# A change to a kernel

A Trainium2 kernel in Tile. Each change is traced through the code before it is run; then its result is given, and at the end why.

## The inputs

From the reference program:

~~~python
D_MODEL = 1024
BATCH = 1
SEQ = 1024
DEPTH = 1
DEC_BATCH = 8
DEC_SEQ = 4
PAST_LEN = 8192
PAGE_SIZE = 128
CONV_WIDTH = 3
W_CONV = D_MODEL
D_SG = D_MODEL
SG_CHUNK = 128
SG_GROUPS = 4
N_MEM = 256
MEM_HEADS = 4
MEM_HEAD_DIM = D_MODEL // MEM_HEADS
D_ATT = MEM_HEADS * MEM_HEAD_DIM
N_BRANCH = 3
D_FF = 2816
D_IN = 3 * W_CONV + 2 * D_SG + D_ATT + N_BRANCH * D_MODEL
EPS = 1e-6
kernel_name = "gated_branch_shortconv_sgu_memattn_convffn_step"
_first_inputs = setup_inputs
_narrow_inputs = setup_inputs
~~~

The reference program's inputs, by name, type and shape:

~~~text
x_prompt: float32 [1, 1024, 1024]
x_sample: float32 [8, 4, 1024]
mem_prompt: float32 [1, 256, 1024]
cache_conv_a: float32 [1, 8, 2, 1024]
cache_conv_ffn: float32 [1, 8, 2, 5632]
cache_mem_k: float32 [1, 8, 256, 4, 256]
cache_mem_v: float32 [1, 8, 256, 4, 256]
norm_mix_g: float32 [1, 1024]
w_in: float32 [1, 1024, 9216]
conv_a_w: float32 [1, 3, 1024]
sg_ln_g: float32 [1, 1024]
sg_w: float32 [1, 4, 128, 128]
sg_b: float32 [1, 4, 128]
norm_mem_g: float32 [1, 1024]
w_k: float32 [1, 1024, 1024]
w_v: float32 [1, 1024, 1024]
w_o: float32 [1, 1024, 1024]
norm_ffn_g: float32 [1, 1024]
w_up: float32 [1, 1024, 5632]
conv_f_w: float32 [1, 3, 5632]
conv_f_b: float32 [1, 5632]
w_down: float32 [1, 2816, 1024]
norm_final_g: float32 [1024]
~~~

## The kernel

This version passes the check below. Parts that the changes do not touch are left out, as marked.

~~~python
from collections import deque
from contextlib import ExitStack
import concourse.bass as bass
import concourse.tile as tile
from concourse import mybir
from concourse._compat import with_exitstack
from concourse.masks import make_identity
F32 = mybir.dt.float32
F32R = mybir.dt.float32r
AF = mybir.ActivationFunctionType
ALU = mybir.AluOpType
AX = mybir.AxisListType
P = 128
D = 1024
NP = 1024
NB, NS = 8, 4
T = NP + NB * NS
CH = 352
KT = 8
# ... lines 20 to 22 left out
EPS = 1e-6
SLOT = 1088
HB = 2 + NP + NB * 6
PIECES = [(c * CH + o, n) for c in range(3) for o, n in ((0, 128), (128, 128), (256, 96))]
class Slots:
    def __init__(self, pool, n, dtype, name):
        self.free = deque(
            pool.tile([P, SLOT], dtype, name=f"{name}{i}", tag=f"{name}{i}") for i in range(n)
        )
    def get(self):
        return self.free.popleft()
    def put(self, *tiles):
        self.free.extend(tiles)
def v3(t, a, b):
    return t[:, : a * b].rearrange("p (a b) -> p a b", b=b)
def f32(ap):
    return ap.bitcast(F32)
@with_exitstack
def layer_step(ctx: ExitStack, tc: tile.TileContext, I, O):
    nc = tc.nc
    mmul = nc.tensor.matmul
    x_p, x_s = I["x_prompt"][0], I["x_sample"].rearrange("b t d -> (b t) d")
    w_in, w_o, w_up, w_down = (I[n][0] for n in ("w_in", "w_o", "w_up", "w_down"))
    const = ctx.enter_context(tc.tile_pool(name="const", bufs=1))
    ring = ctx.enter_context(tc.tile_pool(name="ring", bufs=2))
    small = ctx.enter_context(tc.tile_pool(name="small", bufs=4))
    psm = ctx.enter_context(tc.tile_pool(name="psm", bufs=3, space=bass.MemoryType.PSUM))
    psa = ctx.enter_context(tc.tile_pool(name="psa", bufs=4, space=bass.MemoryType.PSUM))
    psc = ctx.enter_context(tc.tile_pool(name="psc", bufs=1, space=bass.MemoryType.PSUM))
    dram = ctx.enter_context(tc.tile_pool(name="dram", bufs=1, space=bass.MemoryType.DRAM))
    zhi = const.tile([P, KT, T], F32R, name="zhi")
    zlo = const.tile([P, KT, T], F32R, name="zlo")
    S = const.tile([P, KT, T], F32, name="S")
    ident = const.tile([P, P], F32, name="ident")
    ones = const.tile([P, P], F32, name="ones")
    fold = const.tile([P, 32], F32, name="fold")
    vec = const.tile([P, 224], F32, name="vec")
    hal_a = const.tile([P, 8, 16], F32, name="hal_a")
# ... lines 61 to 66 stand in the diff
    def col(i):
        return vec[:, i : i + 1]
    def bank(tag="aux"):
        pool = {"aux": psa, "mm": psm, "acc": psc}[tag]
        return pool.tile([P, 512], F32, name=tag, tag=tag)
    aux = deque()
    slots_left = [1]
    def weave():
        n = -(-len(aux) // slots_left[0])
# ... lines 76 to 79 left out
    def pace(n):
        slots_left[0] = n
    def drain():
        while aux:
            aux.popleft()()
    units = []
    def unit_cols(w, c0, k0=0, nk=KT, cols=P, hold=False):
        src = w[k0 * P : (k0 + nk) * P, c0 : c0 + cols]
        units.append((src.rearrange("(k p) c -> p k c", p=P), nk, cols, hold))
# ... lines 89 to 94 left out
    for n in ("w_k", "w_v"):
        for half in range(2):
            for k in range(0, KT, 2):
                unit_cols(I[n][0], half * 512, k0=k, nk=2, cols=512)
    for h in range(4):
        f0, f1 = 2 * h, 2 * h + 1
        seq = [("q", f0), ("q", f1)]
        for f in (f0, f1):
            seq += [("h", f), ("c", f), ("b", f)]
        for n in ("u", "gB", "gA", "gM"):
# ... lines 105 to 113 stand in the diff
            unit_cols(w_down, q * w, k0=j0, nk=nk, cols=w)
    for j in range(NJ):
        unit_cols(w_up, j * P)
        if j in DOWN:
            down_units(*DOWN[j])
        unit_cols(w_up, FF + j * P)
    for c in range(3):
        down_units(18, 4)
    state = {"loaded": 0, "split": 0, "used": 0}
    stage, split, kept = {}, {}, {}
    def load_unit():
        i = state["loaded"]
        if i < len(units):
            src, nk, cols, _ = units[i]
            t = ring.tile([P, nk, cols], F32, name="ws", tag="ws", bufs=3)
# ... lines 129 to 131 left out
    def split_unit():
        i = state["split"]
        if i < len(units):
            _, nk, cols, hold = units[i]
            t = stage.pop(i)
            if hold:
                kept[i] = rs.get(), rs.get()
                hi, lo = (v3(x, nk, cols) for x in kept[i])
            else:
                hi = ring.tile([P, nk, cols], F32R, name="wh", tag="wh", bufs=3)
                lo = ring.tile([P, nk, cols], F32R, name="wl", tag="wl", bufs=3)
            nc.scalar.copy(out=hi, in_=t)
            nc.vector.tensor_tensor(out=lo, in0=t, in1=f32(hi), op=ALU.subtract)
            split[i] = (hi, lo)
            state["split"] += 1
    def next_unit():
        i = state["used"]
        while state["split"] <= i:
            if state["loaded"] <= i:
                load_unit()
# ... lines 152 to 159 stand in the diff
    def three(ps, wh, wl, xh, xl, first, last):
        mmul(ps, lhsT=wh, rhs=xh, start=first, stop=False)
        mmul(ps, lhsT=wh, rhs=xl, start=False, stop=False)
        mmul(ps, lhsT=wl, rhs=xh, start=False, stop=last)
    def chunk(w, c, evac, early=None):
        wh, wl = w
        ps = bank("mm")[:, :CH]
        r = slice(c * CH, c * CH + CH)
        for k in range(KT):
            three(ps, wh[:, k, :], wl[:, k, :], zhi[:, k, r], zlo[:, k, r], k == 0, k == KT - 1)
            if k == 0 and early:
                early()
            if k == 3:
                weave()
        evac(c, r, ps)
        weave()
    def main(evac):
        w = next_unit()
        for c in range(3):
            chunk(w, c, evac, ahead if c == 0 else None)
    def rsqrt(ms, out, tmp, n):
# ... lines 181 to 191 stand in the diff
        t0, t1 = c * CH, min((c + 1) * CH, NP)
        segs = [(o[:, t0:t1], lambda k: hb[:, t0 + k : t1 + k])]
        if c == 2:
            hs = hb[:, 1026:HB].rearrange("p (b x) -> p b x", x=6)
            segs.append((o[:, NP:T].rearrange("p (b x) -> p b x", x=4), lambda k: hs[:, :, k : k + 4]))
        return segs
    def conv(c, hb, o, w0, step, first=True):
        for dst, src in segments(c, hb, o):
            if first:
                nc.vector.tensor_scalar_mul(dst, src(2), col(w0 + 2 * step))
# ... lines 202 to 237 left out
        nc.scalar.copy(out=r[: 18 * cnt, :P], in_=b[: 18 * cnt, :P])
        for dst, a, n in ((prompt, 0, 2 * cnt), (sample, 2 * cnt, 16 * cnt)):
# ... lines 240 to 243 left out
    with tc.manual_schedule():
        slots = ctx.enter_context(tc.tile_pool(name="slots", bufs=1))
        fs = Slots(slots, 8, F32, "fs")
        rs = Slots(slots, 9, F32R, "rs")
        tail_f = [slots.tile([P, 18, 4], F32, name=f"tail_f{i}") for i in range(4)]
        tail_f += [slots.tile([P, 18, 2], F32, name=f"tail_g{i}") for i in range(2)]
        held = {}
        def x_load(j):
            held[j] = fs.get()
            load_x(held[j], *PIECES[j])
# ... lines 254 to 260 stand in the diff
            a = I[name][0]
            a = a.rearrange("k (f c) -> (k f) c", c=P) if len(a.shape) == 2 else a.rearrange("(f c) -> f c", c=P)
            nc.scalar.dma_start(out=ra[at : at + n, :P], in_=a)
            at += n
        x_load(1)
        load_unit()
        x_load(2)
# ... lines 268 to 275 stand in the diff
        for base in (0, -4):
            nc.gpsimd.affine_select(
                out=fold.rearrange("p (b t) -> p b t", t=4),
# ... lines 279 to 281 left out
                base=base,
                pattern=[[-8, 8], [-1, 4]],
                channel_multiplier=1,
# ... lines 285 to 294 stand in the diff
            nc.scalar.activation(out=sq[:n, :D], in_=xt[:n, :D], func=AF.Square, accum_out=ss[:n])
            fs.put(sq)
            nc.vector.tensor_scalar(
                out=ms[:n], in0=ss[:n], scalar1=1.0 / D, scalar2=EPS, op0=ALU.mult, op1=ALU.add
            )
            rsqrt(ms, r, tmp, n)
# ... lines 301 to 307 stand in the diff
                f = 4 * half + i
                nc.tensor.transpose(bv[:, i, :], xt[:n, f * P : (f + 1) * P], ident[:n, :n])
            z = fs.get()
            zv = v3(z, 4, n)
            fr = slice(4 * half, 4 * half + 4)
            nc.vector.tensor_tensor(
                out=zv,
                in0=bv,
                in1=vec[:, g + 4 * half : g + 4 * half + 4].unsqueeze(2).to_broadcast([P, 4, n]),
# ... lines 317 to 341 stand in the diff
            def __getitem__(self, key):
                p, k, r = key
                if isinstance(k, slice):
                    return self.v[k.start // 4][p, :, r]
                return self.v[k // 4][p, k % 4, r]
        mh = [rs.get(), rs.get()]
        ml = [rs.get(), rs.get()]
        mhi, mlo = Two(mh), Two(ml)
        mem = []
        def mem_load():
            for i in range(2):
                mem.append(fs.get())
# ... lines 354 to 360 stand in the diff
        wt = rs.get()
        sgb = lng = None
        wtv = v3(wt, 4, 256)
        def prep_sg(g):
            def go():
                t = fs.get()
                nc.sync.dma_start(out=t[:, :P], in_=I["sg_w"][0, g])
                nc.gpsimd.affine_select(
                    out=t[:, :P], in_=t[:, :P], compare_op=ALU.is_ge, fill=0.0, base=0,
                    pattern=[[-1, P]], channel_multiplier=1,
                )
                sg["w", g] = t
            return go
        def prep_sg2(g):
# ... lines 375 to 392 left out
        def prep_sg3(g):
# ... lines 394 to 413 left out
        def prep_rows():
# ... lines 415 to 430 left out
            def go():
                b = bank()
                nc.tensor.transpose(b[:, : cnt * 16], t[0][: cnt * 16, :P], ident[: cnt * 16, : cnt * 16])
                nc.scalar.copy(out=dst[:, i0 : i0 + cnt, :], in_=b[:, : cnt * 16].rearrange("p (i r) -> p i r", r=16))
                fs.put(t[0])
            return [load, go]
        sg = {}
        def sgu_norm(j):
            t0, n = (j * P, P) if j < 8 else (NP, 32)
            def go_t(half):
                def go():
                    b = bank()
                    for i in range(4):
                        nc.tensor.transpose(b[:n, i * P : (i + 1) * P], S[:, 4 * half + i, t0 : t0 + n], ident)
                    if half == 0:
                        sg[j] = small.tile([P, 2, 6], F32, name="bn", tag="bn")
                    sg[j, half] = b
                    nc.vector.bn_stats(out=sg[j][:n, half, :], in_=b[:n, :])
                return go
            def go_n():
                mv = small.tile([P, 2], F32, name="mv", tag="mv")
                nc.vector.bn_aggr(out=mv[:n], in_=sg.pop(j)[:n])
                ms, r, tmp, neg = stat("ms"), stat("r"), stat("tmp"), stat("neg")
# ... lines 454 to 464 left out
                for half in range(2):
                    fr = slice(half * 512, (half + 1) * 512)
# ... lines 467 to 479 left out
        def sgu_mix(j, g):
            def go():
                p = sg["p", j, g // 2]
                b = bank()
                fr = slice(2 * g, 2 * g + 2)
                if j < 8:
                    n, t0, w = P, j * P, wtv[:, g, :]
                    bias = sgb[:, g * P : (g + 1) * P]
                else:
                    n, t0, w = 32, NP, wtsv[:32, g, :]
                    bias = sgb[:, 512 + g * 32 : 512 + (g + 1) * 32]
                bv = b[:, : 4 * n].rearrange("p (f x) -> p f x", f=2)
# ... lines 492 to 495 left out
                dst = S[:, fr, t0 : t0 + n]
# ... lines 497 to 500 left out
                if g % 2:
                    rs.put(sg.pop(("p", j, g // 2)))
            return go
        def sgu_done():
            rs.put(wt)
            fs.put(sgb, lng)
            sg["done"] = True
        sgu = []
        pend = []
        for j in range(9):
# ... lines 511 to 559 stand in the diff
            for f in range(8):
                w = next_unit()
                chunk(w, c, v_evac(f), ahead)
            if c < 2:
                drain()
        drain()
        kv = {}
        def turn_k(q):
            def go():
                b = bank()
                for i in range(2):
                    for mt in range(2):
                        f = 2 * q + i
                        nc.tensor.transpose(
                            b[:, i * 256 + mt * P : i * 256 + (mt + 1) * P], kv["w_k", mt][:, f * P : (f + 1) * P], ident
                        )
                t = fs.get()
                nc.scalar.copy(out=t[:, :512], in_=b)
                nc.scalar.dma_start(out=kT_d[2 * q : 2 * q + 2].rearrange("k p m -> p k m"), in_=v3(t, 2, NM))
                fs.put(t)
# ... lines 580 to 587 stand in the diff
            for mt in range(2):
                kv[name, mt] = fs.get()
            for half in range(2):
                hr = slice(half * 512, (half + 1) * 512)
                ps = [bank("mm"), bank("acc" if half else "mm")]
                for q in range(4):
                    wh, wl = next_unit()
                    for kk in range(2):
                        k = 2 * q + kk
                        for mt in range(2):
                            mr = slice(mt * P, (mt + 1) * P)
                            xh, xl = mhi[:, k, mr], mlo[:, k, mr]
                            first, last = k == 0, k == KT - 1
                            mmul(ps[mt], lhsT=xh, rhs=wh[:, kk, :], start=first, stop=False)
                            mmul(ps[mt], lhsT=xh, rhs=wl[:, kk, :], start=False, stop=False)
                            mmul(ps[mt], lhsT=xl, rhs=wh[:, kk, :], start=False, stop=last)
                        if kk == 0:
                            ahead()
                        weave()
                for mt in range(2):
                    t = kv[name, mt]
                    nc.scalar.copy(out=t[:, hr], in_=ps[mt])
                    if half:
                        nc.scalar.dma_start(out=dst[mt * P : (mt + 1) * P, :], in_=t[:, :D])
                        if name == "w_v":
# ... lines 613 to 619 stand in the diff
        pace(36)
        att = {}
        def att_items(h):
            qh, ql = att["q"]
# ... lines 624 to 626 left out
            def masked():
                qm = [rs.get(), rs.get()]
# ... lines 629 to 638 left out
                def go():
                    t = fs.get()
                    nc.sync.dma_start(
                        out=v3(t, 4, 256),
                        in_=src[2 * i : 2 * i + 2, :, h, :].rearrange("b (m p) d -> p (b m) d", p=P),
                    )
                    att["st", i] = t
                return go
            def turn(i, e):
# ... lines 648 to 664 left out
                def go():
                    t = att["st", i][:, e * 512 : (e + 1) * 512]
                    k = rs.get()
                    nc.scalar.copy(out=k[:, :512], in_=t)
                    nc.vector.tensor_tensor(out=k[:, 512:1024], in0=t, in1=f32(k[:, :512]), op=ALU.subtract)
                    att["k", 2 * i + e] = k
                    if e:
                        fs.put(att.pop(("st", i)))
# ... lines 673 to 745 left out
            def score(i):
                def go():
                    hi, lo = att["kv"]
# ... lines 749 to 788 left out
            def value(i):
                def go():
                    hi, lo = att["kv"]
# ... lines 792 to 814 left out
            for bb in range(8):
                items.append(parts(bb // 2, bb % 2))
                if bb:
                    items.append(against(bb - 1))
                if bb % 2 and bb // 2 + 2 < 4:
                    items.append(fetch(vc, bb // 2 + 2))
            items += [against(7), copied, kv_split, folded_o]
            items += [score(0), score(1), turn_p(0), score(2), turn_p(1), value(0), score(3), turn_p(2)]
# ... lines 823 to 863 stand in the diff
            def q_evac(f):
                dc = f % 2
                def go(c, r, ps):
                    nc.scalar.mul(out=qh[dc][:, r], in_=ps, mul=0.0625)
                    nc.vector.scalar_tensor_tensor(
                        out=ql[dc][:, r], in0=ps, scalar=0.0625, in1=f32(qh[dc][:, r]), op0=ALU.mult, op1=ALU.subtract
                    )
# ... lines 871 to 873 left out
                def go(c, r, ps):
                    nc.scalar.copy(out=hold["h", f][:, r], in_=ps)
# ... lines 876 to 879 left out
                def go(c, r, ps):
                    srcs = hb_parts(c, hb, ps)
                    hs = hf[:, r]
                    hsrc = [hs] if c < 2 else [
                        hs[:, : NP - 2 * CH], hs[:, NP - 2 * CH :].rearrange("p (b x) -> p b x", x=4)
                    ]
                    for (dst, src), hx in zip(srcs, hsrc):
                        nc.vector.tensor_tensor(out=dst, in0=src, in1=hx, op=ALU.mult)
                    conv(c, hb, hf, CA + f, 8)
                    if c == 2:
                        tails(hb, tail_a[f // 4], f % 4)
                        fs.put(hb)
                return go
            def b_evac(f):
                def go(c, r, ps):
                    t = hold["h", f]
                    nc.vector.tensor_tensor(out=t[:, r], in0=ps, in1=t[:, r], op=ALU.mult)
                return go
            def u_evac(f):
                def go(c, r, ps):
                    nc.vector.tensor_tensor(out=S[:, f, r], in0=ps, in1=S[:, f, r], op=ALU.mult)
# ... lines 901 to 906 left out
                def go(c, r, ps):
                    t = sig(ps)
                    nc.vector.tensor_tensor(out=S[:, f, r], in0=S[:, f, r], in1=t, op=ALU.mult)
                return go
            def add_evac(f, get, done):
                def go(c, r, ps):
# ... lines 913 to 918 left out
                    if done:
                        for half in range(2):
                            fr = slice(4 * half, 4 * half + 4)
# ... lines 922 to 925 left out
                        done(c)
                return go
            for i, (n, f) in enumerate(plan[h]):
                if i == 2:
                    att["q"] = (qh, ql)
                    att["f"] = f
                    items = att_items(h)
                    if h:
# ... lines 934 to 948 stand in the diff
                    ev = add_evac(f, lambda f=f: att["ym"][f % 2], wo_ready if f == 7 else None)
                else:
                    ev = {"q": q_evac, "h": h_evac, "c": c_evac, "b": b_evac, "u": u_evac, "gB": gB_evac}[n](f)
# ... lines 952 to 1000 stand in the diff
                else:
                    i = (f + c) % 3
                    sq = sqs[:, i * CH : (i + 1) * CH]
                    nc.scalar.activation(out=sq, in_=S[:, f, r], func=AF.Square)
                    eng = nc.gpsimd if f < 6 else nc.vector
                    eng.tensor_tensor(out=acc[:, r], in0=acc[:, r], in1=sq, op=ALU.add)
            return go
        pr = O["new_conv_a_prompt"][0, 0]
        sa = O["new_conv_a_sample"][0].rearrange("b k c -> (b k) c")
# ... lines 1010 to 1013 left out
        drain()
        for c in range(3):
            for f in range(4, 8):
                chunk(wo[f], c, wo_evac(f))
            drain()
# ... lines 1019 to 1025 left out
        def up_evac(j, half, hold):
# ... lines 1027 to 1035 left out
                def go():
                    a, s, (hi, lo) = hold["a"], hold["s"], act[j]
                    nc.vector.tensor_tensor(out=o[:, r], in0=o[:, r], in1=s[:, r], op=ALU.mult)
                    nc.vector.tensor_tensor(out=o[:, r], in0=o[:, r], in1=a[:, r], op=ALU.mult)
                    nc.scalar.copy(out=hi[:, r], in_=o[:, r])
                    nc.vector.tensor_tensor(out=lo[:, r], in0=o[:, r], in1=f32(hi[:, r]), op=ALU.subtract)
                    if last:
                        fs.put(s, a, o)
                return go
            def go(c, r, ps):
                for dst, src in hb_parts(c, hb, ps):
                    nc.scalar.copy(out=dst, in_=src)
                nc.scalar.activation(
                    out=o[:, r], in_=ps, func=AF.Identity, scale=col(CFW + 88 + i), bias=col(CFB + i)
                )
                conv(c, hb, o, CFW + i, 44, False)
                if c == 2:
                    tails(hb, tail_f[2 * half + j // 4 % 2 if j < 20 else 4 + half], j % 4)
                    fs.put(hb)
                if half:
# ... lines 1056 to 1065 stand in the diff
                three(ps, wh[:, k, fr], wl[:, k, fr], hi[:, r], lo[:, r], k == 0, k == nk - 1)
            f = q * (8 // nk) + fi
            nc.vector.tensor_tensor(out=S[:, f, r], in0=ps, in1=S[:, f, r], op=ALU.add)
        def down_group(j0, nk):
            for q in range(nk):
# ... lines 1071 to 1077 stand in the diff
            for j in range(j0, j0 + nk):
                rs.put(*act.pop(j))
        pf = O["new_conv_ffn_prompt"][0, 0]
        sf = O["new_conv_ffn_sample"][0].rearrange("b k c -> (b k) c")
# ... lines 1082 to 1104 stand in the diff
            aux.append(lambda i=20 + half * NJ, s=4 + half: tail_rows(tail_f[s], i, 2, pf, sf))
# ... lines 1106 to 1119 stand in the diff
                        ys[i] = fs.get()
                        sums[i] = small.tile([P, 2], F32, name="ss2", tag="ss2")
                    nc.scalar.activation(
                        out=ys[i][:n, half * 512 : (half + 1) * 512], in_=b[:n, :], func=AF.Square,
                        accum_out=sums[i][:n, half : half + 1],
                    )
                    if half:
                        nc.vector.tensor_tensor(
                            out=ms[:n, i : i + 1], in0=sums[i][:n, 0:1], in1=sums[i][:n, 1:2], op=ALU.add
                        )
                return go
            def scales(a, b):
                cols = slice(a, b)
                nc.vector.tensor_scalar(
                    out=ms[:, cols], in0=ms[:, cols], scalar1=1.0 / D, scalar2=EPS, op0=ALU.mult, op1=ALU.add
# ... lines 1135 to 1141 stand in the diff
                    nc.vector.scalar_tensor_tensor(
                        out=y, in0=b, scalar=ri, in1=gfin[:n, fr], op0=ALU.mult, op1=ALU.mult
                    )
# ... lines 1145 to 1182 stand in the diff
    "norm_ffn_g", "w_up", "conv_f_w", "conv_f_b", "w_down", "norm_final_g",
]
_OUTS = [
    ("y_prompt", (1, NP, D)),
    ("y_sample", (NB, NS, D)),
    ("new_conv_a_prompt", (1, 1, 2, D)),
# ... lines 1189 to 1195 left out
def kernel(**inputs):
# ... lines 1197 to 1200 left out
    arrays, I, O = {}, {}, {}
    for name in _INS:
        a = np.ascontiguousarray(inputs[name])
        arrays[f"in_{name}"] = a
        I[name] = nc.dram_tensor(f"in_{name}", a.shape, mybir.dt.from_np(a.dtype), kind="ExternalInput").ap()
    for name, shape in _OUTS:
        O[name] = nc.dram_tensor(f"out_{name}", shape, F32, kind="ExternalOutput").ap()
# ... lines 1208 to 1211 left out
~~~

## The check

Each version is built for the chip and then run in the instruction-level simulator with its race detector on. The run must end, and the outputs must be finite and agree with the reference within bounds. A version can fail by a data race, a semaphore race, a deadlock, NaN or inf, wrong values, a read of memory that it has not written, or a refusal by the build. The simulator fills memory that was never written with NaN and refuses most reads of bytes that still belong to an earlier tile. Tile gives a tile its slot at its first write; tiles of one tag take their slots in the order in which the code first writes them, while other ready work may be reordered; a deadlock over slots is found when the kernel is built.

## Change 1, to the kernel above

~~~diff
--- before.py
+++ after.py
@@ -61,6 +61,7 @@
     hal_f = const.tile([P, 44, 16], F32, name="hal_f")
     tail_a = [const.tile([P, 18, 4], F32, name=f"tail_a{i}") for i in range(2)]
     wtsv = const.tile([32, 4, 64], F32R, name="wts")
+    xT_d = dram.tile([3, P, KT, CH], F32, name="xT_d")
     kT_d = dram.tile([8, P, NM], F32, name="kT_d")
     v_d = dram.tile([2, P, D], F32, name="v_d")
     G_MIX, CA, G_FFN, G_MEM, CFB, CFW = 0, 8, 32, 40, 48, 92
@@ -105,9 +106,12 @@
             seq += [(n, f0), (n, f1)]
         plan.append(seq)
         for n, f in seq:
+            if (n, f) == ("gM", 7):
+                for x in range(4, 8):
+                    unit_cols(w_o, x * P, hold=True)
             unit_cols(w_in, COLS[n] + f * P)
-    for f in (4, 5, 6, 7, 0, 1, 2, 3):
-        unit_cols(w_o, f * P, hold=f > 3)
+    for f in range(4):
+        unit_cols(w_o, f * P)
     def down_units(j0, nk):
         w = 1024 // nk
         for q in range(D // w):
@@ -152,8 +156,8 @@
             split_unit()
         state["used"] += 1
         return split.pop(i)
-    def ahead():
-        while state["split"] < min(state["used"] + 2, state["loaded"]):
+    def ahead(n=2):
+        while state["split"] < min(state["used"] + n, state["loaded"]):
             split_unit()
         while state["loaded"] < min(state["used"] + 4, len(units)):
             load_unit()
@@ -181,11 +185,47 @@
         nc.scalar.activation(out=out[:n], in_=ms[:n], func=AF.Sqrt)
         nc.vector.reciprocal(out=out[:n], in_=out[:n])
         nc.vector.tensor_tensor(out=tmp[:n], in0=out[:n], in1=out[:n], op=ALU.mult)
-        nc.vector.tensor_tensor(out=tmp[:n], in0=tmp[:n], in1=ms[:n], op=ALU.mult)
-        nc.vector.tensor_scalar(
-            out=tmp[:n], in0=tmp[:n], scalar1=-0.5, scalar2=1.5, op0=ALU.mult, op1=ALU.add
+        nc.vector.scalar_tensor_tensor(
+            out=tmp[:n], in0=tmp[:n], scalar=-0.5, in1=ms[:n], op0=ALU.mult, op1=ALU.mult
         )
-        nc.vector.tensor_tensor(out=out[:n], in0=out[:n], in1=tmp[:n], op=ALU.mult)
+        nc.vector.scalar_tensor_tensor(
+            out=out[:n], in0=tmp[:n], scalar=1.5, in1=out[:n], op0=ALU.add, op1=ALU.mult
+        )
+    def column_norm(c, g, sums, lo_eng, done=None):
+        r = slice(c * CH, (c + 1) * CH)
+        ms, t, y = (small.tile([P, 3], F32, name=n, tag=n, bufs=2) for n in ("ms3", "tmp3", "y3"))
+        tmp = fs.get()
+        rows = []
+        def total():
+            sums(ms)
+            nc.vector.tensor_scalar(out=ms, in0=ms, scalar1=1.0 / D, scalar2=EPS, op0=ALU.mult, op1=ALU.add)
+            rsqrt(ms, y, t, P)
+        def spread():
+            b = bank()
+            for i in range(3):
+                n = PIECES[3 * c + i][1]
+                mmul(
+                    b[:, i * P : i * P + n], lhsT=y[:n, i : i + 1].to_broadcast([n, P]), rhs=ident[:n, :n],
+                    start=True, stop=True,
+                )
+            rows.append(b)
+        def scale(f):
+            def go():
+                z = tmp[:, (f % 3) * CH : (f % 3 + 1) * CH]
+                nc.vector.scalar_tensor_tensor(
+                    out=z, in0=S[:, f, r], scalar=col(g + f), in1=rows[0][:, :CH], op0=ALU.mult, op1=ALU.mult
+                )
+                nc.scalar.copy(out=zhi[:, f, r], in_=z)
+                lo_eng(f).tensor_tensor(out=zlo[:, f, r], in0=z, in1=f32(zhi[:, f, r]), op=ALU.subtract)
+                if f == 7:
+                    fs.put(tmp)
+                    if done:
+                        done()
+            return go
+        nc.gpsimd.memset(ms, 1.0)
+        return total, spread, [scale(f) for f in range(8)]
+    def either(f):
+        return nc.gpsimd if f % 2 else nc.vector
     def stat(name):
         return small.tile([P, 1], F32, name=name, tag=name)
     def segments(c, hb, o):
@@ -254,7 +294,7 @@
         one = small.tile([P, 1], F32, name="one", tag="one", bufs=1)
         nc.gpsimd.memset(one, 1.0)
         nc.scalar.activation(out=one, in_=one, func=AF.Sqrt)
-        ra, rb = fs.get(), fs.get()
+        ra = fs.get()
         x_load(0)
         at = 0
         for name, n in (("norm_mix_g", 8), ("conv_a_w", 24), ("norm_ffn_g", 8), ("norm_mem_g", 8), ("conv_f_b", 44)):
@@ -268,8 +308,8 @@
         load_unit()
         load_unit()
         cfw = I["conv_f_w"][0].rearrange("k (f c) -> (k f) c", c=P)
-        nc.scalar.dma_start(out=rb[:66, :P], in_=cfw[:66])
-        nc.scalar.dma_start(out=rb[:66, P : 2 * P], in_=cfw[66:])
+        nc.scalar.dma_start(out=ra[:66, P : 2 * P], in_=cfw[:66])
+        nc.scalar.dma_start(out=ra[:66, 2 * P : 3 * P], in_=cfw[66:])
         make_identity(nc, ident)
         nc.gpsimd.memset(ones, 1.0)
         nc.gpsimd.memset(fold, 0.0)
@@ -285,10 +325,10 @@
             )
         def late_consts():
             b = bank()
-            nc.tensor.transpose(b[:, 0:66], rb[:66, :P], ident[:66, :66])
-            nc.tensor.transpose(b[:, 66:132], rb[:66, P : 2 * P], ident[:66, :66])
+            nc.tensor.transpose(b[:, 0:66], ra[:66, P : 2 * P], ident[:66, :66])
+            nc.tensor.transpose(b[:, 66:132], ra[:66, 2 * P : 3 * P], ident[:66, :66])
             nc.vector.tensor_copy(out=vec[:, 92:224], in_=b[:, :132])
-            fs.put(rb)
+            fs.put(ra)
         def norm_scale(xt, n, eng):
             sq = fs.get()
             ss, ms, r, tmp = stat("ss"), stat("ms"), stat("r"), stat("tmp")
@@ -301,7 +341,7 @@
             eng.tensor_scalar(
                 out=xt[:n, :D], in0=xt[:n, :D], scalar1=r[:n], scalar2=1.0, op0=ALU.mult, op1=ALU.mult
             )
-        def norm_half(xt, n, half, g, hi, lo, t0, eng=nc.gpsimd):
+        def norm_half(xt, n, half, g, hi, lo, t0):
             b = bank()
             bv = b[:, : 4 * n].rearrange("p (f t) -> p f t", t=n)
             for i in range(4):
@@ -317,25 +357,40 @@
                 op=ALU.mult,
             )
             nc.scalar.copy(out=hi[:, fr, t0 : t0 + n], in_=zv)
-            def rest():
-                eng.tensor_tensor(
-                    out=lo[:, fr, t0 : t0 + n], in0=zv, in1=f32(hi[:, fr, t0 : t0 + n]), op=ALU.subtract
-                )
-                fs.put(z)
-            return rest
-        def x_scale(j, eng):
-            return lambda: norm_scale(held[j], PIECES[j][1], eng)
-        def x_half(j, half, eng=nc.gpsimd, later=None):
-            def go():
-                t0, n = PIECES[j]
-                rest = norm_half(held[j], n, half, G_MIX, zhi, zlo, t0, eng)
-                if half:
-                    fs.put(held.pop(j))
-                if later is None:
-                    rest()
-                else:
-                    later.append(rest)
-            return go
+            nc.gpsimd.tensor_tensor(
+                out=lo[:, fr, t0 : t0 + n], in0=zv, in1=f32(hi[:, fr, t0 : t0 + n]), op=ALU.subtract
+            )
+            fs.put(z)
+        def x_prep(c, copy):
+            js = range(3 * c, 3 * c + 3)
+            ss = small.tile([P, 3], F32, name="ssx", tag="ssx", bufs=2)
+            free = slice(2 * CH, 2 * CH + 256)
+            def square(i):
+                def go():
+                    n = PIECES[js[i]][1]
+                    nc.scalar.activation(
+                        out=S[:n, 0:4, free], in_=v3(held[js[i]], 4, 256)[:n], func=AF.Square,
+                        accum_out=ss[:n, i : i + 1],
+                    )
+                return go
+            def sums(ms):
+                for i, n in ((slice(0, 2), P), (slice(2, 3), CH - 256)):
+                    nc.vector.tensor_copy(out=ms[:n, i], in_=ss[:n, i])
+            def turn(f):
+                def go():
+                    b = bank()
+                    at = 0
+                    for j in js:
+                        n = PIECES[j][1]
+                        nc.tensor.transpose(b[:, at : at + n], held[j][:n, f * P : (f + 1) * P], ident[:n, :n])
+                        at += n
+                    copy(out=S[:, f, c * CH : (c + 1) * CH], in_=b[:, :CH])
+                    if f == 7:
+                        for j in js:
+                            fs.put(held.pop(j))
+                        nc.scalar.dma_start(out=xT_d[c], in_=S[:, :, c * CH : (c + 1) * CH])
+                return go
+            return [square(i) for i in range(3)], [turn(f) for f in range(8)], sums
         class Two:
             def __init__(self, ts):
                 self.v = [v3(t, 4, NM) for t in ts]
@@ -354,7 +409,7 @@
                 nc.sync.dma_start(out=mem[i][:, :D], in_=I["mem_prompt"][0, i * P : (i + 1) * P, :])
         def mem_half(i, half):
             def go():
-                norm_half(mem[i], P, half, G_MEM, mhi, mlo, i * P)()
+                norm_half(mem[i], P, half, G_MEM, mhi, mlo, i * P)
                 if half:
                     fs.put(mem[i])
             return go
@@ -511,49 +566,55 @@
             a = sgu_norm(j)
             sgu += a[:2] + pend[:2] + [a[2]] + pend[2:]
             pend = [sgu_mix(j, g) for g in range(4)]
-        sgu += pend + [sgu_done]
+        sgu += [lambda: None] * 3 + pend + [sgu_done]
         def v_evac(f):
             def go(c, r, ps):
                 nc.scalar.copy(out=S[:, f, r], in_=ps)
             return go
-        x_scale(0, nc.vector)()
+        squares, turns, sums = x_prep(0, nc.scalar.copy)
+        total, spread, scales = column_norm(0, G_MIX, sums, either)
+        for go in squares:
+            go()
         b = bank()
         nc.tensor.transpose(b[:, 0:92], ra[:92, :P], ident[:92, :92])
         nc.vector.tensor_copy(out=vec[:, :92], in_=b[:, :92])
-        fs.put(ra)
-        x_scale(1, nc.gpsimd)()
-        x_scale(2, nc.gpsimd)()
-        rest = []
-        x_half(0, 0, nc.vector, rest)()
-        x_half(1, 0, nc.vector, rest)()
-        rest[0]()
-        x_half(2, 0, nc.gpsimd, rest)()
-        rest[1]()
-        rest[2]()
-        split_unit()
-        x_half(0, 1, nc.vector, rest)()
-        x_half(1, 1, nc.vector, rest)()
-        rest[3]()
-        x_half(2, 1, nc.gpsimd, rest)()
-        rest[4]()
-        rest[5]()
+        turns[0]()
+        turns[1]()
+        total()
+        turns[2]()
+        spread()
+        for f in range(8):
+            scales[f]()
+            if f + 3 < 8:
+                turns[f + 3]()
+            if f == 1:
+                split_unit()
         for j in range(3, 6):
             x_load(j)
         cf = I["cache_conv_ffn"][0].rearrange("b k c -> (b k) c")
         ca = I["cache_conv_a"][0].rearrange("b k c -> (b k) c")
         hals = [prep_hal(ca, 0, 8, hal_a)] + [prep_hal(cf, i, min(8, 44 - i), hal_f) for i in range(0, 44, 8)]
         todo = [[], [], []]
-        todo[0] = [x_scale(3, nc.gpsimd), x_scale(4, nc.gpsimd), x_half(3, 0), x_half(3, 1), x_scale(5, nc.gpsimd)]
-        todo[0] += [mem_load, x_half(4, 0), x_half(4, 1), late_consts, x_half(5, 0), x_half(5, 1)]
-        todo[0].insert(4, lambda: x_load(6))
-        todo[0] += [lambda: x_load(7), lambda: x_load(8), x_scale(6, nc.gpsimd)]
-        todo[1] = [x_scale(7, nc.gpsimd), x_half(6, 0), x_half(6, 1), x_scale(8, nc.gpsimd)]
-        todo[1] += [x_half(7, 0), x_half(7, 1), prep_rows, prep_sg(0), x_half(8, 0), prep_sg(1), x_half(8, 1)]
-        for g in range(4):
-            todo[1] += [prep_sg2(g)] + ([prep_sg(g + 2)] if g < 2 else []) + [prep_sg3(g)]
-        todo[2] = [lambda i=i: norm_scale(mem[i], P, nc.gpsimd) for i in range(2)]
-        todo[2] += sgu[:2] + [mem_half(0, 0), mem_half(0, 1)] + sgu[2:4] + [mem_half(1, 0), mem_half(1, 1)] + sgu[4:18]
-        sgu = sgu[18:]
+        for c in (1, 2):
+            squares, turns, sums = x_prep(c, nc.scalar.copy)
+            def start(c=c, sums=sums, later=todo[c - 1]):
+                total, spread, scales = column_norm(c, G_MIX, sums, either)
+                total()
+                aux.extend([lambda: None, spread, scales[0]])
+                for f in range(1, 8):
+                    aux.append(scales[f])
+                aux.extend(then[c])
+            todo[c - 1] += squares + [turns[0], turns[1], start] + turns[2:]
+        then = {
+            1: [late_consts] + [lambda j=j: x_load(j) for j in range(6, 9)],
+            2: [mem_load],
+        }
+        todo[1][3:3] = [prep_rows, prep_sg(0), prep_sg(1)]
+        todo[1] += [prep_sg2(0), prep_sg2(1), prep_sg3(0), prep_sg(2), prep_sg3(1), prep_sg(3)]
+        todo[1] += [prep_sg2(2), prep_sg2(3), prep_sg3(2), prep_sg3(3)]
+        todo[2] = [lambda i=i: norm_scale(mem[i], P, nc.gpsimd) for i in range(2)] + sgu[:3]
+        todo[2] += [mem_half(0, 0), mem_half(0, 1), sgu[3], mem_half(1, 0), mem_half(1, 1)] + sgu[4:14]
+        sgu = sgu[14:]
         for c in range(3):
             aux.extend(todo[c])
             pace(16)
@@ -580,8 +641,8 @@
                 if q == 3:
                     fs.put(kv.pop(("w_k", 0)), kv.pop(("w_k", 1)))
             return go
-        aux.extend([hals[0][0]] + sgu[:12] + [hals[0][1]] + sgu[12:24])
-        sgu = sgu[24:]
+        aux.extend([hals[0][0]] + sgu[:10] + [hals[0][1]] + sgu[10:20])
+        sgu = sgu[20:]
         pace(32)
         for name, out in (("w_k", "new_mem_k"), ("w_v", "new_mem_v")):
             dst = O[out][0, 0].rearrange("m h d -> m (h d)")
@@ -613,7 +674,7 @@
                             nc.scalar.dma_start(out=v_d[mt], in_=t[:, :D])
                             fs.put(kv.pop((name, mt)))
                 if name == "w_k":
-                    aux.extend([turn_k(2 * half), turn_k(2 * half + 1)])
+                    aux.extend([lambda: None, turn_k(2 * half), turn_k(2 * half + 1)])
         drain()
         rs.put(*mh, *ml)
         aux.extend(sgu)
@@ -823,41 +884,16 @@
             items += [value(1), turn_p(3), value(2), value(3)]
             return items
         wo = {}
-        turned = [0, 0, 0]
         def wo_take(f):
             def go():
                 wo[f] = next_unit()
                 ahead()
             return go
-        def start_wo():
-            for j in range(5):
-                x_load(j)
-        def turn_x(j, half):
-            def go():
-                t0, n = PIECES[j]
-                if j not in held:
-                    x_load(j)
-                b = bank()
-                bv = b[:, : 4 * n].rearrange("p (f t) -> p f t", t=n)
-                for i in range(4):
-                    f = 4 * half + i
-                    nc.tensor.transpose(bv[:, i, :], held[j][:n, f * P : (f + 1) * P], ident[:n, :n])
-                nc.scalar.copy(out=S[:, 4 * half : 4 * half + 4, t0 : t0 + n], in_=bv)
-                turned[j // 3] += 1
-                if half:
-                    fs.put(held.pop(j))
-                    if j + 5 < 9:
-                        x_load(j + 5)
-            return go
         def wo_ready(c):
-            if c == 0:
-                for f in (4, 5, 6, 7):
-                    aux.append(wo_take(f))
-            for i in range(3):
-                aux.extend([turn_x(3 * c + i, 0), turn_x(3 * c + i, 1)])
-            if c == 2:
-                aux.extendleft([lambda: None] * 2)
-            pace(4 if c < 2 else 6)
+            def x_back():
+                nc.scalar.dma_start(out=S[:, :, c * CH : (c + 1) * CH], in_=xT_d[c])
+            aux.extend([lambda: None] * 2 + [x_back])
+            pace(3)
         for h in range(4):
             qh, ql = [rs.get(), rs.get()], [rs.get(), rs.get()]
             hold = {}
@@ -934,15 +970,17 @@
                         aux.extend(x[0] for x in hals[2 * h - 1 : 2 * h + 1])
                         items[10:10] = [x[1] for x in hals[2 * h - 1 : 2 * h + 1]]
                     aux.extend(items)
-                    pace(68)
+                    pace(62)
                 if n == "u" and h == 0:
                     while not sg.get("done"):
                         aux.popleft()()
-                if n == "gM" and f % 2 == 0:
+                if n == "gM":
                     drain()
-                    rs.put(*qh, *ql)
-                    if h == 3:
-                        start_wo()
+                    if f % 2 == 0:
+                        rs.put(*qh, *ql)
+                    if f == 6:
+                        aux.extend(wo_take(x) for x in range(4, 8))
+                        pace(5)
                 if n == "gA":
                     ev = add_evac(f, lambda f=f: hold["h", f], None)
                 elif n == "gM":
@@ -952,49 +990,20 @@
                 main(ev)
         acc, sqs = fs.get(), fs.get()
         def norm2(c):
-            r = slice(c * CH, (c + 1) * CH)
-            tmp = fs.get()
-            ms, t, y = (small.tile([P, 3], F32, name=n, tag=n, bufs=2) for n in ("ms3", "tmp3", "y3"))
-            rows = []
-            def total():
+            def sums(ms):
                 b = bank()
                 for i in range(3):
                     t0, n = PIECES[3 * c + i]
                     mmul(b[:n, i : i + 1], lhsT=acc[:, t0 : t0 + n], rhs=ones[:, 0:1], start=True, stop=True)
                 for i, n in ((slice(0, 2), P), (slice(2, 3), CH - 256)):
-                    nc.vector.tensor_scalar(
-                        out=ms[:n, i], in0=b[:n, i], scalar1=1.0 / D, scalar2=EPS, op0=ALU.mult, op1=ALU.add
-                    )
-                rsqrt(ms, y, t, P)
-            def spread():
-                b = bank()
-                for i in range(3):
-                    n = PIECES[3 * c + i][1]
-                    mmul(
-                        b[:, i * P : i * P + n], lhsT=y[:n, i : i + 1].to_broadcast([n, P]), rhs=ident[:n, :n],
-                        start=True, stop=True,
-                    )
-                rows.append(b)
-            def scale(f):
-                def go():
-                    z = tmp[:, (f % 3) * CH : (f % 3 + 1) * CH]
-                    nc.vector.scalar_tensor_tensor(
-                        out=z, in0=S[:, f, r], scalar=col(G_FFN + f), in1=rows[0][:, :CH], op0=ALU.mult, op1=ALU.mult
-                    )
-                    nc.scalar.copy(out=zhi[:, f, r], in_=z)
-                    eng = nc.gpsimd if f % 2 else nc.vector
-                    eng.tensor_tensor(out=zlo[:, f, r], in0=z, in1=f32(zhi[:, f, r]), op=ALU.subtract)
-                    if f == 7:
-                        fs.put(tmp)
-                        if c == 2:
-                            fs.put(acc, sqs)
-                return go
-            nc.gpsimd.memset(ms[96:, 2:3], 1.0)
-            return [lambda: None, total, lambda: None, spread] + [scale(f) for f in range(8)]
+                    nc.vector.tensor_copy(out=ms[:n, i], in_=b[:n, i])
+            total, spread, scales = column_norm(
+                c, G_FFN, sums, either, (lambda: fs.put(acc, sqs)) if c == 2 else None
+            )
+            no = lambda: None
+            return [no, no, total, no, no, no, spread] + scales
         def wo_evac(f):
             def go(c, r, ps):
-                while turned[c] < 6:
-                    aux.popleft()()
                 nc.vector.tensor_tensor(out=S[:, f, r], in0=ps, in1=S[:, f, r], op=ALU.add)
                 if f == 0:
                     nc.scalar.activation(out=acc[:, r], in_=S[:, f, r], func=AF.Square)
@@ -1056,10 +1065,9 @@
                     nc.scalar.activation(out=hold["s"][:, r], in_=o[:, r], func=AF.Sigmoid)
                     aux.append(gate(r, c == 2))
             return go
-        def down(w, q, j0, nk, fi, c):
+        def down(w, q, j0, nk, fi, r):
             wh, wl = w
-            ps = bank("mm")[:, :CH]
-            r = slice(c * CH, (c + 1) * CH)
+            ps = bank("mm")[:, : r.stop - r.start]
             for k in range(nk):
                 hi, lo = act[j0 + k]
                 fr = slice(fi * P, (fi + 1) * P)
@@ -1071,7 +1079,7 @@
                 w = next_unit()
                 for fi in range(8 // nk):
                     for c in range(3):
-                        down(w, q, j0, nk, fi, c)
+                        down(w, q, j0, nk, fi, slice(c * CH, (c + 1) * CH))
                         if fi == 0 and c == 0:
                             ahead()
                         weave()
@@ -1082,23 +1090,27 @@
         for j in range(NJ):
             hold = {}
             if j == 0:
-                wa, ea = next_unit(), up_evac(0, 0, hold)
-                ahead()
-                wg, eg = next_unit(), up_evac(0, 1, hold)
-                for c in range(2):
-                    chunk(wa, c, ea)
-                    if c == 1:
-                        drain()
-                    chunk(wg, c, eg)
-                chunk(wa, 2, ea)
-                chunk(wg, 2, eg, ahead)
+                hold1 = {}
+                first = []
+                for x, half, hd in ((0, 0, hold), (0, 1, hold), (1, 0, hold1)):
+                    first.append((next_unit(), up_evac(x, half, hd)))
+                    for c in range(2):
+                        chunk(first[-1][0], c, first[-1][1], (lambda: ahead(3 - len(first))) if c == 0 else None)
+                drain()
+                for i, (w, ev) in enumerate(first):
+                    chunk(w, 2, ev, (lambda: ahead(i)) if i else None)
             else:
                 for half in range(2):
+                    if j == 1:
+                        hold = hold1
+                        if half == 0:
+                            continue
                     main(up_evac(j, half, hold))
                     if j in DOWN and half == 0:
                         down_group(*DOWN[j])
-            pace(1)
             if j % 4 == 3:
+                aux.extend([lambda: None] * 2)
+                pace(3)
                 for half in range(2):
                     aux.append(lambda i=j - 3 + half * NJ, s=2 * half + j // 4 % 2: tail_rows(tail_f[s], i, 4, pf, sf))
         for half in range(2):
@@ -1106,14 +1118,15 @@
         gfin = fs.get()
         nc.sync.dma_start(out=gfin[:, :D], in_=I["norm_final_g"].partition_broadcast(P))
         nc.scalar.activation(out=one, in_=one, func=AF.Sqrt)
-        def finish(c):
+        def finish(a0, a1, end):
+            rows = [(t, min(P, NP - t)) if t < NP else (t, T - NP) for t in range(a0, a1, P)]
             banks, ys, sums = {}, {}, {}
-            ms, r, tmp = (small.tile([P, 3], F32, name=n, tag=n, bufs=2) for n in ("ms3", "tmp3", "y3"))
+            ms, r, tmp = (small.tile([P, 4], F32, name=n, tag=n, bufs=2) for n in ("ms4", "tmp4", "y4"))
             nc.gpsimd.memset(ms, 1.0)
             def turn(i, half):
                 def go():
-                    t0, n = PIECES[3 * c + i]
-                    b = banks[i, half] = bank("mm" if c == 2 and half else "aux")
+                    t0, n = rows[i]
+                    b = banks[i, half] = bank("mm" if end and half else "aux")
                     for k in range(4):
                         nc.tensor.transpose(b[:n, k * P : (k + 1) * P], S[:, 4 * half + k, t0 : t0 + n], ident)
                     if i not in ys:
@@ -1135,7 +1148,7 @@
                 )
                 rsqrt(ms[:, cols], r[:, cols], tmp[:, cols], P)
             def out(i, half, dve):
-                t0, n = PIECES[3 * c + i]
+                t0, n = rows[i]
                 fr = slice(half * 512, (half + 1) * 512)
                 y, b, ri = ys[i][:n, fr], banks.pop((i, half))[:n, :], r[:n, i : i + 1]
                 if dve:
@@ -1145,38 +1158,39 @@
                 else:
                     nc.scalar.activation(out=y, in_=b, func=AF.Copy, scale=ri)
                     nc.gpsimd.tensor_tensor(out=y, in0=y, in1=gfin[:n, fr], op=ALU.mult)
-                m = min(n, NP - t0)
-                nc.sync.dma_start(out=O["y_prompt"][0, t0 : t0 + m, fr], in_=y[:m])
-                if m < n:
-                    nc.sync.dma_start(out=O["y_sample"].rearrange("b t d -> (b t) d")[:, fr], in_=y[m:n])
+                dst = O["y_prompt"][0, t0 : t0 + n] if t0 < NP else O["y_sample"].rearrange("b t d -> (b t) d")
+                (nc.sync if dve else nc.scalar).dma_start(out=dst[:, fr], in_=y)
                 if half:
                     fs.put(ys.pop(i))
-            return turn, scales, out
+            return len(rows), turn, scales, out
+        ends = ((0, 384), (640, T), (384, 640))
         pace(4)
-        for c in range(3):
-            turn, scales, out = finish(c)
+        for a0, a1 in ends:
+            end = a0 == 384
+            n, turn, scales, out = finish(a0, a1, end)
             for q in range(4):
                 w = next_unit()
                 for fi in range(2):
-                    down(w, q, 18, 4, fi, c)
+                    down(w, q, 18, 4, fi, slice(a0, a1))
                     if fi == 0:
                         ahead()
                     weave()
-                if c == 2 and q == 1:
-                    aux.extend(turn(i, 0) for i in range(3))
+                if end and q == 1:
+                    aux.extend(turn(i, 0) for i in range(n))
                     pace(4)
-            if c < 2:
-                for i in range(3):
+            if not end:
+                for i in range(n):
                     aux.extend([turn(i, 0), turn(i, 1)])
                     aux.append(lambda i=i, scales=scales: scales(i, i + 1))
                     aux.append(lambda i=i, out=out: (out(i, 0, True), out(i, 1, True)))
                 pace(8)
         drain()
-        for i in range(3):
+        for i in range(2):
             turn(i, 1)()
-        scales(0, 3)
-        for i, half, dve in ((0, 0, True), (0, 1, False), (1, 0, True), (1, 1, False), (2, 0, True), (2, 1, True)):
-            out(i, half, dve)
+        scales(0, 2)
+        for i in range(2):
+            out(i, 0, True)
+            out(i, 1, i == 1)
 _INS = [
     "x_prompt", "x_sample", "mem_prompt", "cache_conv_a", "cache_conv_ffn", "cache_mem_k", "cache_mem_v",
     "norm_mix_g", "w_in", "conv_a_w", "sg_ln_g", "sg_w", "sg_b", "norm_mem_g", "w_k", "w_v", "w_o",
~~~

### Trace

1. Hunks in diff order.
   - `xT_d` is a new DRAM tile [3,128,8,352].
   - The four held `w_o` units move in front of ("gM",7).
   - `ahead(n)` gets a parameter.
   - `rsqrt` is fused, and `column_norm` is added (tags ms3/tmp3/y3, one `fs` slot, one aux bank).
   - `rb` folds into `ra`.
   - `x_prep` replaces the row normalisation: S holds x transposed, with scratch in S columns 704:960.
   - The `todo` and `sgu` splits shift.
   - `x_back` reloads x from `xT_d`, replacing `turn_x`; the `turned` guard goes.
   - `pace(62)` and earlier `wo_take` calls are set.
   - `norm2` uses `column_norm`.
   - `down` takes a slice.
   - The first three up units run their chunks 0 and 1 before any chunk 2.
   - `finish` covers ranges 0:384, 640:1056 and 384:640.

2. Arithmetic of `rsqrt`: tmp = out², then (tmp·−0.5)·ms, then (tmp+1.5)·out. This is the same Newton step. In `column_norm` the `rsqrt(ms, y, t, P)` call reads all 128 rows; `memset(ms, 1.0)` writes them first, and `sums` overwrites 128, 128 and 96 rows. No unwritten row is read.

3. `spread`: stationary y[:n,i] broadcast [n,128] times ident[:n,:n] gives y[t] on each partition, at columns 0, 128 and 256..351, inside one bank. Each matmul has start=True. The Trainium skill's PSUM page says such a flag clears bits and leaves data; nothing accumulates here, so the three pieces stay. `scale` reads one PSUM operand and one SBUF tensor, which is legal. The GpSimd subtract reads z, zhi and zlo, all SBUF.

4. Does the squares' scratch harm S? `free` is 704:960. For c=0 and c=1 those columns hold nothing yet. For c=2 the squares precede turns 0..7, which write all of 704:1056 afterwards. v_evac for chunk c writes S only after all eight scales and the `xT_d` DMA have been issued, since `drain()` ends each earlier chunk. Tile tracks these tiles' reads and writes.

5. `fs` has 8 slots. Opening: ra, three x, tmp = 5. Chunk 0: ra, x3..x5, tmp = 5; turn 7 frees three, then late_consts frees ra and x6..x8 load. Chunk 1: three x, sgb, lng, two sg tiles, then tmp in `start`: 8, just fitting, and turn 7 gives three back before `prep_sg2`. The inside of `prep_rows` and `prep_sg2` is left out.

6. Aux banks (4): `rows[0]` lives through scales 0..7 while turns 3..7 take banks between them. Would turn 6 need that bank? Slots come from a free pool, and turns 3..5 are evacuated by their own copies, so three banks keep circulating.

7. Unit order against use. Units run ...gA6, gA7, gM6, wo4..wo7, gM7. `wo_take` is queued at gM6 with pace 5 and main has six weaves, so four takes happen there; the `drain()` at gM7 covers the rest. gM7's `next_unit` then gets its own weights.

8. `rs` (9): at gA7 the early `ahead()` splits wo4, which takes two held slots while qh and ql hold four. Is attention still holding slots? `pace(62)` starts at i=2; gA7 is the twelfth main from there, so 66 weaves have passed. The queue is empty by then if the omitted end of `weave` decrements as the name suggests. At gM6 qh/ql return before wo5 is split; four held units need 8 of 9.

9. `x_back`: it is queued in `wo_ready(c)`, called after the chunk's last add. The printed `drain()` before the f=4..7 loop issues all three reloads before any `wo_evac`, so removing the `turned` loop loses no order. Its write to S follows the earlier S readers by tracking, and its read of `xT_d` follows the store.

10. Up section. Let u be the first unit; on entry u and u+1 are split and loaded = u+4. ahead(2): split u+3, loaded u+5. ahead(1): loaded u+6. ahead(0): loaded u+7. Unsplit tiles are then u+3..u+6, four, with "ws" having bufs=3. Is it a deadlock? The load of u+6 waits for the split of u+3, issued later by `ahead(1)` in first[1]'s chunk 2. That split needs wh of u, freed by first[0]'s chunk 2, which needs zhi/zlo, u's weights and an mm bank. Nothing in that chain needs the load of u+6, and ready work on other engines may go ahead of it. No cycle appears, unless `manual_schedule` forces one global order, which is not shown.

11. `fs` in the same section: hb and o for three evacs plus s would be about 7; acc, sqs and a norm tmp would make 10 if norm2(2) were unfinished. Eight weaves pass before the third evac is made; the pace for norm2 is in omitted lines, so this is not decided.

12. Gates: `pace(1)` per j is gone, but `slots_left` would fall to its floor after each `pace(3)`; gates are FIFO, and a `down_group` follows a whole main of six weaves. The act tiles are written before being read. j=1 skips half 0, already run with `hold1`, and half 1 uses the same dict.

13. `finish`: rows are 3 of 128; 640, 768, 896 plus (1024,32); then 384, 512. Widths 384, 416 and 256 fit a bank. ms4 has four columns, bufs=2; the first range's 12 items are spent in the second range's 8 weaves before the third memset. The end takes two aux and two mm banks. Destination slices match [n,512], the sample being 32 rows.

14. Weighing: no printed line gives a certain fault. The riskiest points are the fourth "ws" load in step 10, closed by the later split not depending on it, and the `fs` counts of steps 5 and 11. If it failed, a build-time refusal or slot deadlock would come first. The forecast is a pass.

Verdict before the run: it passes the check (chance of passing: 70 in 100).

### Result

The version passed the check.

## Why change 1 passed

A near version deadlocked:

~~~text
DeadlockException: Deadlock detected!
Tile ws_10492 (needed by I-10493, InstDMACopy from kernel.py::133) is waiting for a slot of tag 'ws' (without tag= or offset=, a tile's tag is its name) of pool 'ring' (bufs=3); all of that tag's slots are held by ws_10218, ws_10303, ws_9698.
Tile wh_10299 (needed by I-10301, InstTensorCopy from kernel.py::147) is waiting for a slot of tag 'wh' (without tag= or offset=, a tile's tag is its name) of pool 'ring' (bufs=3); all of that tag's slots are held by wh_10214, wh_9604, wh_9694.
[cut]
~~~

From that version to this one:

~~~diff
--- before.py
+++ after.py
@@ -157,6 +157,6 @@
         state["used"] += 1
         return split.pop(i)
-    def ahead():
-        while state["split"] < min(state["used"] + 2, state["loaded"]):
+    def ahead(n=2):
+        while state["split"] < min(state["used"] + n, state["loaded"]):
             split_unit()
         while state["loaded"] < min(state["used"] + 4, len(units)):
@@ -1096,8 +1096,8 @@
                     first.append((next_unit(), up_evac(x, half, hd)))
                     for c in range(2):
-                        chunk(first[-1][0], c, first[-1][1], ahead if c == 0 and len(first) < 3 else None)
+                        chunk(first[-1][0], c, first[-1][1], (lambda: ahead(3 - len(first))) if c == 0 else None)
                 drain()
                 for i, (w, ev) in enumerate(first):
-                    chunk(w, 2, ev, ahead if i else None)
+                    chunk(w, 2, ev, (lambda: ahead(i)) if i else None)
             else:
                 for half in range(2):
~~~

The place most open to a break is the `j == 0` section, where three units keep their weights until chunk 2 while `wh` has bufs=3. With u the first unit, u and u+1 enter split, and `ahead(2)` in the first unit's chunk 0 splits u+2. That fills `wh`.

The next two calls, `ahead(1)` and `ahead(0)`, split nothing, because `split` already equals u+3. They only load u+5 and u+6. Unit u+3 is split by `ahead(i)` with i=1, in the second unit's chunk 2, after the first unit's chunk 2 has made its last reads of u. The load of u+6 waits for that split.

The near version's plain `ahead` in the second unit's chunk 0 asked for u+3 at once. The ids fit this: wh_10299 is u+3, blocked by wh_9604, wh_9694 and wh_10214 (u, u+1, u+2), whose last readers come later in code order. ws_9698, ws_10218 and ws_10303 would be u+3, u+4 and u+5; ws_10492, u+6, waits behind them. The part of the message shown does not print what closes the cycle. Likely it is the evacuation `nc.scalar.copy` calls, which follow the blocked split copy on the same engine.

The deciding rule comes from the code and the message: a slot frees only after its tile's last access, here its last reader.

On a chip. No chip run of this version is shown, and a pass in the simulator leaves that open.

The trace in hindsight. Step 10 decided it: it names the four unsplit `ws` units u+3 to u+6, and says the split of u+3 "needs wh of u, freed by first[0]'s chunk 2". It gave the fourth "ws" load first place, though the `wh` order is what the near run shows to be critical. The code shows step 9 wrong in its reason. `acc` is first written by `wo_evac(0)`, so the chunks of f=0..3 must run in the left-out lines before the printed `drain()`, and that drain cannot issue the reloads "before any `wo_evac`". The order rests instead on the weaves after `pace(3)` in `wo_ready`, which issue each `x_back` before the first `wo_evac` of its chunk. Step 3 has a slip without effect: the GpSimd subtract reads z and zhi and writes zlo.

The result settles the doubt of step 11 on `fs` slots and that of step 10 on `manual_schedule`. Steps 5, 8 and 12 leaned on left-out lines: `prep_rows`, `prep_sg2` and the end of `weave`.

To carry over. When a change makes several weight units stay live across a reordered loop, count the split tiles against the tag's bufs at each prefetch call, and check, where `manual_schedule` fixes the order on each engine, that no split needing a further slot is written ahead of work on its engine that the last reader of the oldest unit waits for.
